# A change to a kernel

A Trainium2 kernel in Tile. Each change is traced through the code before it is run; then its result is given, and at the end why.

## The reference

~~~python
import jax, jax.numpy as jnp
from jax import lax
import numpy as np
D_MODEL = 1024
BATCH = 1
SEQ = 1024
DEPTH = 1
CHUNK = 64
HG_HEADS = 8
HG_DK = 64
HG_DV = 64
HG_WIDTH = HG_HEADS * HG_DK
CONV_WIDTH = 512
CONV_K = 3
N_BRANCH = 2
PEER_HEADS = 8
PEER_NKEYS = 128
PEER_N = PEER_NKEYS * PEER_NKEYS
PEER_QDIM = 256
PEER_HALF = PEER_QDIM // 2
PEER_TOPK = 16
PEER_BLOCK = 128
EPS = 1e-6
IN_SPLITS = [HG_WIDTH] * 4 + [CONV_WIDTH] * 3 + [N_BRANCH * D_MODEL]
IN_COLS = sum(IN_SPLITS)
kernel_name = "hybrid_hgrn2_shortconv_peer_block"
def rmsnorm(x, g):
    xf = x.astype(jnp.float32)
    y = xf * lax.rsqrt(jnp.mean(xf * xf, axis=-1, keepdims=True) + EPS)
    return (y * g.astype(jnp.float32)).astype(x.dtype)
def hgrn2_chunkwise(q, k, log_f, v):
    b_, s_, h_, dk = q.shape
    dv = v.shape[-1]
    nc = s_ // CHUNK
    def to_chunks(t):
        return t.astype(jnp.float32).reshape(b_, nc, CHUNK, h_, t.shape[-1]).transpose(1, 0, 3, 2, 4)
    qc, kc, fc, vc = to_chunks(q), to_chunks(k), to_chunks(log_f), to_chunks(v)
    causal = jnp.tril(jnp.ones((CHUNK, CHUNK), dtype=bool))
    def step(state, inp):
        q_, k_, lf, v_ = inp
        b = jnp.cumsum(lf, axis=-2)
        b_last = b[..., -1:, :]
        o_inter = jnp.einsum('bhtd,bhde->bhte', q_ * jnp.exp(b), state)
        rel = jnp.where(causal[:, :, None], b[..., :, None, :] - b[..., None, :, :], -jnp.inf)
        scores = jnp.einsum('bhtd,bhsd,bhtsd->bhts', q_, k_, jnp.exp(rel))
        o = o_inter + jnp.einsum('bhts,bhse->bhte', scores, v_)
        new_state = (jnp.exp(b_last[..., 0, :])[..., None] * state
                     + jnp.einsum('bhsd,bhse->bhde', k_ * jnp.exp(b_last - b), v_))
        return new_state, o
    s0 = jnp.zeros((b_, h_, dk, dv), jnp.float32)
    _, o = lax.scan(step, s0, (qc, kc, fc, vc))
    return o.transpose(1, 0, 3, 2, 4).reshape(b_, s_, h_, dv)
def causal_depthwise_conv(u, w):
    c = u.shape[-1]
    return lax.conv_general_dilated(
        u, w[:, None, :].astype(u.dtype), window_strides=(1,), padding=[(CONV_K - 1, 0)],
        dimension_numbers=('NWC', 'WIO', 'NWC'), feature_group_count=c)
def peer_ffn(h, w_query, keys1, keys2, expert_u, expert_v):
    b_, s_, d = h.shape
    t = b_ * s_
    hf = h.reshape(t, d)
    q = (hf @ w_query).reshape(t, PEER_HEADS, 2, PEER_HALF)
    s1 = jnp.einsum('thc,hnc->thn', q[:, :, 0], keys1)
    s2 = jnp.einsum('thc,hnc->thn', q[:, :, 1], keys2)
    v1, i1 = lax.top_k(s1, PEER_TOPK)
    v2, i2 = lax.top_k(s2, PEER_TOPK)
    cand_s = (v1[..., :, None] + v2[..., None, :]).reshape(t, PEER_HEADS, PEER_TOPK * PEER_TOPK)
    cand_i = (i1[..., :, None] * PEER_NKEYS + i2[..., None, :]).reshape(t, PEER_HEADS, PEER_TOPK * PEER_TOPK)
    top_s, top_pos = lax.top_k(cand_s, PEER_TOPK)
    idx = jnp.take_along_axis(cand_i, top_pos, axis=-1)
    gate = jax.nn.softmax(top_s.astype(jnp.float32), axis=-1).astype(h.dtype)
    nb = t // PEER_BLOCK
    def block(args):
        hb, ib, gb = args
        act = jax.nn.gelu(jnp.einsum('thkd,td->thk', expert_u[ib], hb), approximate=False)
        return jnp.einsum('thk,thkd->td', gb * act, expert_v[ib])
    out = lax.map(block, (hf.reshape(nb, PEER_BLOCK, d),
                          idx.reshape(nb, PEER_BLOCK, PEER_HEADS, PEER_TOPK),
                          gate.reshape(nb, PEER_BLOCK, PEER_HEADS, PEER_TOPK)))
    return out.reshape(b_, s_, d)
def setup_inputs(seed: int = 0) -> dict:
    key = jax.random.key(seed)
    ks = jax.random.split(key, 18)
    f32 = jnp.float32
    nrm = lambda k, shape, scale: jax.random.normal(k, shape, f32) * scale
    gain = lambda k, shape: 1.0 + 0.02 * jax.random.normal(k, shape, f32)
    return {
        "x": jax.random.normal(ks[0], (BATCH, SEQ, D_MODEL), f32),
        "norm_mix_g": gain(ks[1], (DEPTH, D_MODEL)),
        "w_in": nrm(ks[2], (DEPTH, D_MODEL, IN_COLS), D_MODEL ** -0.5),
        "hg_lb_logits": nrm(ks[3], (DEPTH + 1, HG_WIDTH), 0.1),
        "hg_out_norm_g": gain(ks[4], (DEPTH, HG_WIDTH)),
        "conv_w": nrm(ks[5], (DEPTH, CONV_K, CONV_WIDTH), CONV_K ** -0.5),
        "w_branch_hg": nrm(ks[6], (DEPTH, HG_WIDTH, D_MODEL), HG_WIDTH ** -0.5),
        "w_branch_conv": nrm(ks[7], (DEPTH, CONV_WIDTH, D_MODEL), CONV_WIDTH ** -0.5),
        "w_out": nrm(ks[8], (DEPTH, D_MODEL, D_MODEL), D_MODEL ** -0.5),
        "norm_ffn_g": gain(ks[9], (DEPTH, D_MODEL)),
        "peer_w_query": nrm(ks[10], (DEPTH, D_MODEL, PEER_HEADS * PEER_QDIM), D_MODEL ** -0.5),
        "peer_keys1": nrm(ks[11], (DEPTH, PEER_HEADS, PEER_NKEYS, PEER_HALF), PEER_HALF ** -0.5),
        "peer_keys2": nrm(ks[12], (DEPTH, PEER_HEADS, PEER_NKEYS, PEER_HALF), PEER_HALF ** -0.5),
        "peer_u": nrm(ks[13], (DEPTH, PEER_N, D_MODEL), D_MODEL ** -0.5),
        "peer_v": nrm(ks[14], (DEPTH, PEER_N, D_MODEL), PEER_HEADS ** -0.5),
        "norm_final_g": gain(ks[15], (D_MODEL,)),
    }
def reference(x, norm_mix_g, w_in, hg_lb_logits, hg_out_norm_g, conv_w, w_branch_hg,
              w_branch_conv, w_out, norm_ffn_g, peer_w_query, peer_keys1, peer_keys2,
              peer_u, peer_v, norm_final_g):
    b_, s_, _ = x.shape
    lb_all = jnp.cumsum(jax.nn.softmax(hg_lb_logits.astype(jnp.float32), axis=0), axis=0)
    split_at = list(np.cumsum(IN_SPLITS)[:-1])
    for l in range(DEPTH):
        h = rmsnorm(x, norm_mix_g[l])
        proj = h @ w_in[l]
        hq, hf, hi, hg, cb, cc, ch, gates = jnp.split(proj, split_at, axis=-1)
        lb = lb_all[l]
        q = jax.nn.silu(hq.astype(jnp.float32)) * (HG_DK ** -0.5)
        sig = jax.nn.sigmoid(hf.astype(jnp.float32))
        forget = lb + (1.0 - lb) * sig
        k = 1.0 - forget
        log_f = jnp.log(forget)
        rs = lambda t: t.reshape(b_, s_, HG_HEADS, -1)
        o = hgrn2_chunkwise(rs(q), rs(k), rs(log_f), rs(hi))
        o = o * lax.rsqrt(jnp.mean(o * o, axis=-1, keepdims=True) + EPS)
        o = o * hg_out_norm_g[l].astype(jnp.float32).reshape(HG_HEADS, HG_DV)
        y_a = (o.reshape(b_, s_, HG_WIDTH) * jax.nn.silu(hg.astype(jnp.float32))).astype(x.dtype)
        y_b = cb * causal_depthwise_conv(cc * ch, conv_w[l])
        g_a, g_b = jnp.split(jax.nn.sigmoid(gates), 2, axis=-1)
        merged = g_a * (y_a @ w_branch_hg[l]) + g_b * (y_b @ w_branch_conv[l])
        x = x + merged @ w_out[l]
        x = x + peer_ffn(rmsnorm(x, norm_ffn_g[l]), peer_w_query[l], peer_keys1[l],
                         peer_keys2[l], peer_u[l], peer_v[l])
    return rmsnorm(x, norm_final_g)
_drawn_inputs = setup_inputs
def setup_inputs(seed=0):
    import zlib
    import numpy as np
    out = dict(_drawn_inputs(seed))
    spreads = {}
    factors = {'hg_lb_logits': 4.449,
     'hg_out_norm_g': 11.979,
     'norm_final_g': 23.435,
     'norm_ffn_g': 10.985}
    for name, (base, spread) in spreads.items():
        noise = np.random.default_rng([zlib.crc32(name.encode()), seed]).standard_normal(out[name].shape)
        drawn = base * np.exp(spread * noise) if base else spread * noise
        out[name] = __import__('jax').numpy.asarray(drawn.astype(out[name].dtype))
    for name, factor in factors.items():
        out[name] = (out[name] * factor).astype(out[name].dtype)
    return out
~~~

## The kernel

This version passes the check below. Parts that the changes do not touch are left out, as marked.

~~~python
import contextlib
import types
import numpy as np
import concourse.bacc as bacc
import concourse.bass as bass
import concourse.tile as tile
from concourse import mybir
from concourse.bass_utils import run_bass_kernel_spmd
F32 = mybir.dt.float32
F32R = mybir.dt.float32r
BF16 = mybir.dt.bfloat16
F16 = mybir.dt.float16
I32 = mybir.dt.int32
U32 = mybir.dt.uint32
AF = mybir.ActivationFunctionType
ALU = mybir.AluOpType
AX = mybir.AxisListType
PSUM = bass.MemoryType.PSUM
DRAM = bass.MemoryType.DRAM
P = 128
D = 1024
KK = D // P
TOKENS = 1024
GROUP = 256
CHUNK = 64
HALF = CHUNK // 2
PAIRS = 4
HEADS = 8
TOPK = 16
PICKS = HEADS * TOPK
NKEYS = 128
LEVELS = (32, 16, 8, 4, 2, 1)
EPS = 1e-6
RSQRT_MAGIC = 1597463007.0
BQ, BF, BG, BCB, BCC, BCH, BGA, BGB = 0, 4, 12, 16, 20, 24, 28, 36
NB = [TOPK // (a + 1) for a in range(TOPK)]
OFF = np.concatenate([[0], np.cumsum(NB)[:-1]]).astype(int).tolist()
NCAND = int(sum(NB))
ITEM = {F32: 4, F32R: 4, U32: 4, I32: 4, F16: 2, BF16: 2}
ALWAYS = {"z": (112, 163.5), "g": (300, 325)}
MIXER = {"w": (0, 24), "h0": (24, 32), "h1": (32, 40), "yy": (40, 48), "y": (48, 80), "o": (80, 88), "a": (200, 224.75)}
EXPERTS = {"v": (0, 24), "raw": (24, 32), "s1": (32, 40), "s0": (40, 48), "ht": (48, 80), "e0": (80, 88),
           "e1": (216, 224), "ph": (200, 216)}
TB = 32
DENSE = range(2, 6)
BY_ROW = (0, 1, 6, 7)
IN_PSUM = 3
RUSH = 5.4
ROWS_AT_ONCE = 4
T_REC, T_GATES, T_W, T_POST, T_FRONT, T_PICK = 92.0, 6.4, 55.0, 92.0, 170.0, 10.89
T_SOON, T_ROWS, ROW_STEP = 300.0, 1e4, 7.5
FROM = 2
T_GB, T_FIRST = 27, 40.0
ROW_STEPS, T_DENSE = 290, 1330.0
LEV, GRAM, STATE, MERGE, NORM, PICK, SPREAD, OUT = 11.55, 1.944, 0.864, 4.752, 3.24, 31.25, 1.296, 3.24
def zipped(a, b, every):
    n = 0
    for _ in a:
        yield
        n += 1
        if n % every == 0:
            next(b, None)
            yield
    run_all(b)
def chain(*gens):
    for g in gens:
        yield from g
def run_all(g):
    for _ in g:
        pass
def halves(ap, ln):
    r = ap.rearrange(f"p {'j ' * (len(ap.shape) - 2)}(a two l) -> p {'j ' * (len(ap.shape) - 2)}a two l", two=2, l=ln)
    return r[..., 0, :], r[..., 1, :]
def vector_time(ins):
    n = max(int(np.prod([c for _, c in list(x.ap)[1:]])) for x in (*ins.ins, *ins.outs) if hasattr(x, "ap"))
    return .06 + n / 960
def tensor_time(ins):
    n = int(np.prod([c for _, c in list(ins.outs[0].ap)[1:]]))
    return max(n, 64) * (4 if ins.ins[0].dtype == F32 else 1) / 2400
class Ring:
    def __init__(self, layer, at):
        self.layer, self.at, self.i = layer, list(at), 0
    def take(self, dims, dtype=F32):
        self.i += 1
        return self.layer.view(self.at[(self.i - 1) % len(self.at)], dims, dtype)
    def more(self, at):
        j = self.i % len(self.at)
        self.at, self.i = [*at, *self.at[j:], *self.at[:j]], 0
class Layer:
    def __init__(self, tc, a, out):
        self.tc, self.nc, self.a, self.out = tc, tc.nc, a, out
        self.idx, self.gate, self.pt = {}, {}, {}
        self.clock, self.live = 0, []
        self.mixed = self.merged = self.posted = self.picked = -1
        self.row_steps, self.stop = 0, False
    def view(self, kb, dims, dtype=F32):
        n = int(np.prod(dims)) * ITEM[dtype]
        region, (lo, hi) = next((r, b) for r, b in self.regions.items() if b[0] <= kb < b[1])
        at = round((kb - lo) * 256)
        assert n % 4 == 0 and at + n // 4 <= (hi - lo) * 256, (kb, dims)
        v = self.mem[region][:, at:at + n // 4]
        if dtype is not F32:
            v = v.bitcast(dtype)
        if len(dims) == 1:
            return v
        names = "abcd"[:len(dims)]
        return v.rearrange(f"p ({' '.join(names)}) -> p {' '.join(names)}", **dict(zip(names, dims)))
    def ring(self, kb, size, n=1):
        return Ring(self, kb if isinstance(kb, (list, tuple)) else [kb + size * j for j in range(n)])
    @contextlib.contextmanager
    def fresh(self, name, side="left"):
        with self.tc.tile_pool(name="mem_" + name, bufs=1, side=side) as self.pools[name]:
            self.region(name)
            yield
    def region(self, name):
        lo, hi = self.regions[name]
        self.mem[name] = self.pools[name].tile([P, round((hi - lo) * 256)], F32, tag="mem_" + name, name="mem_" + name)
    def place(self):
        r, M = self.ring, types.SimpleNamespace()
        M.h, M.big = (24, 32), (112, 128)
        M.y, M.yh = 40, 44
        M.xs, M.gmix_kb = r(200, 4, 2), 208
        M.f0, M.f1, M.fu = r(212, 1), r(213, 1), r(214, 1.125)
        M.lev = r(48, 8, 2)
        M.t0, M.t1, M.qs, M.k, M.b, M.hgs = (r(64 + i, 1) for i in range(6))
        M.kb, M.sc = r(70, .5, 2), r(71, .5, 2)
        M.sq, M.hr = r(72, 1), r(73, 1)
        M.v_kb, M.gm, M.u = 74, r(76, 2), r(78, 1.125)
        M.gffn_kb, M.ms, M.xr = 216, r(152, 1, 2), r(144, 2, 2)
        M.s, M.qt, M.kr = r(144, 1, 4), r(148, 1, 2), r(162, .5, 2)
        M.pt_kb = 154
        M.stage, M.ix_kb = r(200, 16), 163
        M.o, M.q = r((80, 84, 220), 4), r((56, 60), 4)
        return M
    def place_picks(self, q):
        r, M, at = self.ring, types.SimpleNamespace(), self.M.big[q]
        M.top_kb, M.topi_kb = at, at + 2
        M.pr, M.fi, M.ci = r(at + 4, 3.25), r(at + 4, 1), r(at + 7.25, 1.625)
        M.cv, M.eq, M.tvp = r(at + 8.875, 1.625), r(at + 8.875, 1.625), r(at + 10.5, .5, 2)
        M.gt, M.pf, M.xf = r(at + 11.5, .5), r(at + 12, .5), r(at + 12.5, .5)
        M.xu, M.i12 = r(at + 13, 1), r(at + 14, 1)
        return M
    def place_dense(self):
        r, M = self.ring, types.SimpleNamespace()
        M.wide = (48, 64)
        M.vhl, M.ph = r(0, 8, 3), r(200, 2, 8)
        M.whi, M.wlo, M.whi_more, M.wlo_more = r(40, 2, 2), r(44, 2, 2), (32, 34), (36, 38)
        M.xe = M.vraw = r(112, 4, 2)
        M.acc_kb = 120
        M.wt, M.ga, M.wraw = r(144, 8, 2), r((124, 126, 160), 2), r(24, 4, 2)
        M.rows = (80, 84, 216, 220)
        return M
    def ps(self):
        return self.psum.tile([P, 512], F32, tag="ps", name="ps")
    def rsqrt(self, out, ms, n):
        v = self.nc.vector
        y = self.small.tile([P, n], F32, tag="rs_y", name="rs_y")
        t = self.small.tile([P, n], F32, tag="rs_t", name="rs_t")
        v.tensor_scalar(y.bitcast(I32), ms.bitcast(I32), -0.5, RSQRT_MAGIC, op0=ALU.mult, op1=ALU.add)
        for i in range(3):
            v.scalar_tensor_tensor(t, y, -0.5, ms, op0=ALU.mult, op1=ALU.mult)
            v.tensor_tensor(t, t, y, op=ALU.mult)
            v.scalar_tensor_tensor(out if i == 2 else y, t, 1.5, y, op0=ALU.add, op1=ALU.mult)
    def rstd(self, xs):
        nc, n = self.nc, len(xs)
        ms = self.small.tile([P, n], F32, tag="ms", name="ms")
        r = self.small.tile([P, n], F32, tag="rstd", name="rstd")
        junk = self.small.tile([P, D], F32, tag="rest", name="junk", bufs=1)
        for i, x in enumerate(xs):
            nc.scalar.activation(junk, x, AF.Square, accum_out=ms[:, i:i + 1])
        nc.vector.tensor_scalar(ms, ms, 1.0 / D, EPS, op0=ALU.mult, op1=ALU.add)
        self.rsqrt(r, ms, n)
        return [r[:, i:i + 1] for i in range(n)]
    def split(self, hi, lo, src):
        self.nc.scalar.activation(hi, src, AF.Copy)
        self.nc.vector.tensor_tensor(lo, src, hi.bitcast(F32), op=ALU.subtract)
    def block(self, src, dims):
        raw = self.wraw.take(dims)
        self.nc.sync.dma_start(raw, src)
        return raw
    def whole(self, w, act, k, n):
        ps = self.ps()[:, :n]
        for kk in range(k):
            self.nc.tensor.matmul(ps, w[:, kk, :], act[:, kk, :], start=kk == 0, stop=kk == k - 1)
        return ps
    def transpose_whole(self, dst, src, t):
        for q in range(2):
            ps = self.ps()
            for j in range(4):
                kk = 4 * q + j
                self.nc.tensor.transpose(ps[:, j * P:(j + 1) * P], src[:, kk * P:(kk + 1) * P], self.ident)
            self.nc.scalar.copy(dst[:, 4 * q:4 * q + 4, t * P:(t + 1) * P], ps.rearrange("p (k t) -> p k t", k=4))
    def weights(self, src, dims):
        rows, cols = dims
        raw, step = self.wraw.take(dims), 512 // cols
        self.nc.sync.dma_start(raw, src)
        w = []
        for i in range(0, rows, step):
            hi, lo = self.whi.take([step, cols], F32R), self.wlo.take([step, cols], F32R)
            self.split(hi, lo, raw[:, i:i + step, :])
            w += [(hi[:, j, :], lo[:, j, :]) for j in range(step)]
        return w
    def mm3(self, ps, lhs, rhs, first, last, **kw):
        (lh, ll), (rh, rl) = lhs, rhs
        mm = self.nc.tensor.matmul
        mm(ps, lh, rh, start=first, stop=False, **kw)
        mm(ps, lh, rl, start=False, stop=False, **kw)
        mm(ps, ll, rh, start=False, stop=last, **kw)
    def proj(self, w, act, k, n):
        ps, mm = self.ps()[:, :n], self.nc.tensor.matmul
        for kk in range(k):
            for part in range(2):
                mm(ps, w[kk][0], act[part][:, kk, :], start=kk == part == 0, stop=False)
            if kk % ROWS_AT_ONCE == ROWS_AT_ONCE - 1:
                for j in range(kk - ROWS_AT_ONCE + 1, kk + 1):
                    mm(ps, w[j][1], act[0][:, j, :], start=False, stop=j == k - 1)
        return ps
    def transpose_split(self, dst, src, t):
        for q in range(2):
            ps = self.ps()
            for j in range(4):
                kk = 4 * q + j
                self.nc.tensor.transpose(ps[:, j * P:(j + 1) * P], src[:, kk * P:(kk + 1) * P], self.ident)
            v = ps.rearrange("p (k t) -> p k t", k=4)
            sl = (slice(None), slice(4 * q, 4 * q + 4), slice(t * P, (t + 1) * P))
            self.split(dst[0][sl], dst[1][sl], v)
    def build(self):
        tc = self.tc
        nt = TOKENS // P
        with (
            tc.tile_pool(name="const", bufs=1) as self.const,
            tc.tile_pool(name="small", bufs=2) as self.small,
            tc.tile_pool(name="picks", bufs=1) as self.picks,
            tc.tile_pool(name="mem_z", bufs=1) as pool_z,
            tc.tile_pool(name="mem_g", bufs=1) as pool_g,
            tc.tile_pool(name="dram", bufs=1, space=DRAM) as self.dram,
            tc.tile_pool(name="psum", bufs=8, space=PSUM) as self.psum,
        ):
# ... lines 239 to 242 left out
            self.x2d = [self.dram.tile([P, D], F32, tag=f"x2d{t}", name=f"x2d{t}") for t in range(nt)]
            self.h2d = [self.dram.tile([P, D], F32, tag=f"h2d{t}", name=f"h2d{t}") for t in range(nt)]
            self.schedule()
    def schedule(self):
        nd, last = len(DENSE) * P, self.place_dense()
        self.wd = self.dram.tile([nd // TB, P, NKEYS, TB], F32, tag="wd", name="wd")
        self.wraw = self.ring(0, 4, 6)
        self.M = M = self.place()
        self.rows = self.ring(300, 4, 4)
        rows = self.gather(BY_ROW)
        with contextlib.ExitStack() as parts:
            for name in ("w", "h0", "h1", "yy", "y", "o"):
                parts.enter_context(self.fresh(name))
            parts.enter_context(self.fresh("a", side="right"))
            self.gmix, self.gffn = self.view(M.gmix_kb, [D]), self.view(M.gffn_kb, [D])
            self.nc.sync.dma_start(self.gmix, self.a["norm_mix_g"].broadcast_to([P, D]))
            G = [types.SimpleNamespace(no=g, n0=GROUP * g, q=g % 2, ready=False, conv=False) for g in range(TOKENS // GROUP)]
            run_all(self.front(G[0], self.first_norm(G[0])))
            self.nc.sync.dma_start(self.gffn, self.a["norm_ffn_g"].broadcast_to([P, D]))
            for g in G:
                must = [(self.recurrence(g), T_REC), (self.gates_b(g), T_GB), (self.gates_a(g), T_GATES)]
                more = []
                if g.no:
                    must.append((self.post(G[g.no - 1]), T_SOON if g.no == 1 else T_POST))
                    more.append((self.picks_of(G[g.no - 1]), T_PICK))
                if g.no + 1 < len(G):
                    nxt = G[g.no + 1]
                    more.append((self.front(nxt, list(self.first_norm(nxt))), T_FRONT if g.no else T_FIRST))
                if g.no == 1:
                    more.append((self.paced(rows), T_ROWS))
                if g.no == FROM:
                    M.lev = self.ring(48, 8)
                    more.append((self.all_gates(DENSE, G[3]), T_W))
                self.together(must, more)
            self.together([(self.post(G[3]), T_POST)], [], True)
        self.regions = ALWAYS | EXPERTS
        with contextlib.ExitStack() as parts:
            for name in ("v", "raw", "s1", "s0", "ht", "e0"):
                parts.enter_context(self.fresh(name))
            for name in ("e1", "ph"):
                parts.enter_context(self.fresh(name, side="right"))
            self.whi, self.wlo, self.wraw = last.whi, last.wlo, last.wraw
            self.rows.more(last.rows)
            self.interleave(zipped(self.dense(last, DENSE[0] * P, nd), self.picks_of(G[3]), 4), rows)
            run_all(rows)
    def paced(self, rows):
        while 0 not in self.idx:
            yield 1
        while not self.stop:
            last = next(i for i in reversed(self.traced()) if i.engine == mybir.EngineType.DVE)
            with self.tc.issue_after(last):
                next(rows)
            self.row_steps += 1
            yield ROW_STEP
    def traced(self):
        return self.nc.cur_bb.bb.instructions
    def together(self, must, more, to_end=False):
        for x in self.live:
            if x.total < T_ROWS:
                x.total = RUSH * x.total
        new = [types.SimpleNamespace(g=g, total=total, done=0, wake=0) for g, total in (*must, *more)]
        self.live += new
        must = [x for x in self.live if x.total < T_ROWS] if to_end else new[:len(must)]
        while any(x in must for x in self.live):
            ready = [x for x in self.live if x.wake <= self.clock]
            if not ready:
                self.clock = min(x.wake for x in self.live)
                continue
            x = min(ready, key=lambda x: x.done / x.total)
            at = len(self.traced())
            pause = next(x.g, "end")
            pe = sum(tensor_time(i) for i in self.traced()[at:] if i.engine == mybir.EngineType.PE)
            self.clock += pe
            x.done += pe + .2
            x.wake = self.clock
            if pause == "end":
                self.live = [y for y in self.live if y is not x]
            else:
                x.wake = self.clock + (pause or 0)
    def interleave(self, main, rows):
        done = 0.0
        at = len(self.traced())
        left, all_pe = ROW_STEPS - self.row_steps, T_DENSE
        m = 0
        for _ in main:
            new = self.traced()[at:]
            at += len(new)
            done += sum(tensor_time(i) for i in new if i.engine == mybir.EngineType.PE)
            mine = [i for i in new if i.engine == mybir.EngineType.DVE]
            due = int(left * done / all_pe) - m
            if due > 0 and mine:
                with self.tc.issue_after(mine[-1]):
                    for _ in range(due):
                        next(rows, None)
                        m += 1
                at = len(self.traced())
    def constants(self):
        nc, a, c = self.nc, self.a, self.const
        def load(name, shape):
            t = c.tile(shape, F32, tag="c_" + name, name="c_" + name)
            nc.sync.dma_start(t, a[name])
            return t
# ... lines 345 to 347 left out
        self.keep = c.tile([P, GROUP], BF16, tag="keep", name="keep")
# ... lines 349 to 351 left out
        self.iota_x = c.tile([P, NCAND], F16, tag="iota_x", name="iota_x")
# ... lines 353 to 357 left out
        self.eps = c.tile([P, 1], F32, tag="eps", name="eps")
        nc.vector.memset(self.eps, EPS)
        m = c.tile([P, PAIRS], F32, tag="lb_m", name="lb_m")
        e = c.tile([P, PAIRS, 2], F32, tag="lb_e", name="lb_e")
        s = c.tile([P, PAIRS], F32, tag="lb_s", name="lb_s")
        self.lb = c.tile([P, PAIRS], F32, tag="lb", name="lb")
        self.oml = c.tile([P, PAIRS], F32, tag="oml", name="oml")
# ... lines 365 to 369 left out
        nc.vector.tensor_tensor(self.lb, e[:, :, 0], s, op=ALU.mult)
        nc.vector.tensor_scalar(self.oml, self.lb, -1.0, 1.0, op0=ALU.mult, op1=ALU.add)
        self.carry = c.tile([P, 4, 2], F32, tag="carry", name="carry")
        nc.vector.memset(self.carry, 0.0)
        self.state = []
        for p in range(PAIRS):
            two = [c.tile([P, P], F32, tag=f"st{p}{i}", name=f"st{p}{i}") for i in range(2)]
            for s_ in two:
                nc.vector.memset(s_, 0.0)
            self.state.append(two)
    def first_norm(self, G):
        nc, a, M = self.nc, self.a, self.M
        xs = [M.xs.take([D]) for _ in range(2)]
        for t, x in enumerate(xs):
            nc.sync.dma_start(x, a["x"][G.n0 + t * P:G.n0 + (t + 1) * P, :])
        for x, r in zip(xs, self.rstd(xs)):
            nc.vector.scalar_tensor_tensor(x, x, r, self.gmix, op0=ALU.mult, op1=ALU.mult)
            yield x
    def front(self, G, xs):
        nc, M, n = self.nc, self.M, GROUP
        G.ready = G.conv = False
        while G.no > 1 and self.posted < G.no - 2:
            yield 1
        G.h = h = self.view(M.h[G.q], [KK, n])
        G.y = y = self.view(M.y, [4, n])
        for t, x in enumerate(xs):
            self.transpose_whole(h, x, t)
            yield
        G.ready = True
        while self.mixed < G.no - 1:
            yield 1
        for j in range(4):
            cc = self.whole(self.w_in(BCC + j), h, KK, n)
            ccs = M.f0.take([n])
            nc.scalar.copy(ccs, cc[:, :n])
            ch = self.whole(self.w_in(BCH + j), h, KK, n)
            u = M.fu.take([n + 2])
            nc.vector.tensor_copy(u[:, 0:2], self.carry[:, j, :])
            nc.vector.tensor_tensor(u[:, 2:], ccs, ch[:, :n], op=ALU.mult)
            nc.vector.tensor_copy(self.carry[:, j, :], u[:, n:n + 2])
            yield
            cb = self.whole(self.w_in(BCB + j), h, KK, n)
            s = M.f1.take([n])
            nc.scalar.activation(s, u[:, 0:n], AF.Copy, scale=self.convw[:, j, 0:1])
            for i in (1, 2):
                nc.vector.scalar_tensor_tensor(s, u[:, i:i + n], self.convw[:, j, i:i + 1], s,
                                               op0=ALU.mult, op1=ALU.add)
            nc.vector.tensor_tensor(y[:, j, :], s, cb[:, :n], op=ALU.mult)
            yield
        G.conv = True
    def w_in(self, blk):
        return self.block(self.a["w_in"][blk], [KK, P])
    def gates_b(self, G):
        nc, M, n = self.nc, self.M, GROUP
        while self.picked < G.no - 2 or not G.conv:
            yield 1
        G.mb = self.view(M.big[G.q], [KK, n])
        for c in range(8):
            gp = self.whole(self.w_in(BGB + c), G.h, KK, n)
            sg = M.u.take([n])
            nc.scalar.activation(sg, gp[:, :n], AF.Sigmoid)
            m = self.whole(self.block(self.a["w_conv"][c], [4, P]), G.y, 4, n)
            nc.vector.tensor_tensor(G.mb[:, c, :], sg, m[:, :n], op=ALU.mult)
            yield
        self.mixed = G.no
    def gates_a(self, G):
        nc, n = self.nc, GROUP
        while self.picked < G.no - 2:
            yield 1
        G.sga = self.view(self.M.big[G.q] + 8, [KK, n])
        for c in range(8):
            gp = self.whole(self.w_in(BGA + c), G.h, KK, n)
            nc.scalar.activation(G.sga[:, c, :], gp[:, :n], AF.Sigmoid)
            yield
    def recurrence(self, G):
        nc, M, n, w = self.nc, self.M, GROUP, self.w_in
        while not G.ready:
            yield 1
        h = G.h
        G.yh = y = self.view(M.yh, [4, n])
        nt = n // P
        v = self.view(M.v_kb, [nt, 2 * P])
        for p in range(PAIRS):
            fp = self.whole(w(BF + p), h, KK, n)
            k, b, fg = M.k.take([n]), M.b.take([n]), M.t1.take([n])
            nc.scalar.activation(fg, fp[:, :n], AF.Sigmoid)
            nc.vector.tensor_scalar(fg, fg, self.oml[:, p:p + 1], self.lb[:, p:p + 1], op0=ALU.mult, op1=ALU.add)
            nc.vector.tensor_scalar(k, fg, -1.0, 1.0, op0=ALU.mult, op1=ALU.add)
            nc.scalar.activation(fg, fg, AF.Ln)
            nc.vector.tensor_tensor_scan(b, self.keep[:, :n], fg, 0.0, op0=ALU.mult, op1=ALU.add)
            yield
            qp = self.whole(w(BQ + p), h, KK, n)
            sg = M.t0.take([n])
            nc.scalar.activation(sg, qp[:, :n], AF.Sigmoid)
            qs = M.qs.take([n])
            nc.vector.scalar_tensor_tensor(qs, qp[:, :n], 0.125, sg, op0=ALU.mult, op1=ALU.mult)
            yield
            lv, el = self.decays(qs, k, b)
            since = self.clock
            gp = self.whole(w(BG + p), h, KK, n)
            hgs = M.hgs.take([n])
            nc.scalar.activation(hgs, gp[:, :n], AF.Sigmoid)
            nc.vector.tensor_tensor(hgs, hgs, gp[:, :n], op=ALU.mult)
            yield
            if p % 2 == 0:
                vps = [self.ps() for _ in range(nt)]
                for kh in range(2):
                    wv = self.block(self.a["w_v"][p // 2, kh], [4, 2 * P])
                    for t in range(nt):
                        tk = slice(t * P, (t + 1) * P)
                        for i in range(4):
                            kk = 4 * kh + i
                            nc.tensor.matmul(vps[t][:, :2 * P], h[:, kk, tk], wv[:, i, :],
                                             start=kk == 0, stop=kk == KK - 1)
                    yield
                for t in range(nt):
                    nc.scalar.copy(v[:, t, :], vps[t][:, :2 * P])
            yield max(since + LEV - self.clock, 0)
            while self.merged < G.no - 1:
                yield 1
            yield from self.chunks(p, lv, el, qs, k, v[:, :, (p % 2) * P:(p % 2) * P + P], hgs, y)
    def post(self, G):
        nc, a, M, n = self.nc, self.a, self.M, GROUP
        nt, n0 = n // P, G.n0
        mg = self.view(M.h[G.q], [KK, n])
        for c in range(8):
            m = self.whole(self.block(a["w_hg"][c], [4, P]), G.yh, 4, n)
            s = M.ms.take([n])
            nc.vector.tensor_tensor(s, G.sga[:, c, :], m[:, :n], op=ALU.mult)
            nc.gpsimd.tensor_tensor(mg[:, c, :], s, G.mb[:, c, :], op=ALU.add)
            yield
        self.merged = G.no
        yield MERGE
        x2 = self.view(M.big[G.q], [nt, D])
        for half in range(2):
            pst = [self.ps() for _ in range(nt)]
            cols = slice(512 * half, 512 * half + 512)
            for q in range(2):
                for kh in range(2):
                    wo = self.block(a["w_out"][2 * half + q, kh], [4, 2 * P])
                    for t in range(nt):
                        tk = slice(t * P, (t + 1) * P)
                        for i in range(4):
# ... lines 513 to 515 left out
                    yield
            for t in range(nt):
                xr = M.xr.take([512])
                nc.sync.dma_start(xr, a["x"][n0 + t * P:n0 + (t + 1) * P, cols])
                nc.vector.tensor_tensor(x2[:, t, cols], pst[t], xr, op=ALU.add)
            yield
        h2 = self.view(M.big[G.q] + 8, [nt, D])
        ht = self.view(M.h[G.q], [KK, n])
        for t, r in enumerate(self.rstd([x2[:, t, :] for t in range(nt)])):
            nc.sync.dma_start(self.x2d[n0 // P + t], x2[:, t, :])
            nc.vector.scalar_tensor_tensor(h2[:, t, :], x2[:, t, :], r, self.gffn, op0=ALU.mult, op1=ALU.mult)
            nc.sync.dma_start(self.h2d[n0 // P + t], h2[:, t, :])
        yield NORM
        for t in range(nt):
            self.transpose_whole(ht, h2[:, t, :], t)
            yield
        G.mem = mem = self.place_picks(G.q)
        G.top = top = self.view(mem.top_kb, [nt, 2 * HEADS, TOPK])
        G.topi = topi = self.view(mem.topi_kb, [nt, 2 * HEADS, TOPK], U32)
        todo = []
        def scores(c, qt):
            kr = M.kr.take([NKEYS])
            nc.sync.dma_start(kr, a["keys"][c])
            sp = self.ps()
            for t in range(nt):
                tk = slice(t * P, (t + 1) * P)
                nc.tensor.matmul(sp[:, tk], qt[:, tk], kr, start=True, stop=True)
            s = M.s.take([n])
            nc.scalar.copy(s, sp[:, :n])
            todo.extend((top[:, t, c, :], topi[:, t, c, :], s[:, t * P:(t + 1) * P]) for t in range(nt))
            if len(todo) == 8:
                self.top16(todo)
                todo.clear()
        last = None
        for c in range(2 * HEADS):
            qp = self.whole(self.block(a["w_query"][c], [KK, P]), ht, KK, n)
            qt = M.qt.take([n])
            nc.scalar.copy(qt, qp[:, :n])
            if last:
                scores(*last)
            last = c, qt
            yield
        scores(*last)
        self.posted = G.no
    def picks_of(self, G):
        while self.posted < G.no:
            yield 1
        for t in range(GROUP // P):
            yield from self.pick(G.n0 // P + t, G.top[:, t], G.topi[:, t], G.mem)
        self.picked = G.no
    def decays(self, qs, k, b):
        nc, m = self.nc, GROUP
        lv = self.M.lev.take([8, m])
        for li, ln in enumerate(LEVELS):
            b0, b1 = halves(b, ln)
            e0, e1 = halves(lv[:, li, :], ln)
            mid = b0[:, :, ln - 1:ln].broadcast_to([P, m // (2 * ln), ln])
            nc.gpsimd.tensor_tensor(e0, mid, b0, op=ALU.subtract)
            nc.gpsimd.tensor_tensor(e1, b1, mid, op=ALU.subtract)
        bc = b.rearrange("p (c l) -> p c l", l=CHUNK)
        ec = lv[:, 6, :].rearrange("p (c l) -> p c l", l=CHUNK)
        nc.gpsimd.tensor_tensor(ec, bc[:, :, CHUNK - 1:CHUNK].broadcast_to([P, m // CHUNK, CHUNK]), bc,
                                op=ALU.subtract)
        nc.scalar.activation(lv[:, 0:7, :], lv[:, 0:7, :], AF.Exp)
        nc.scalar.activation(lv[:, 7, :], b, AF.Exp)
        el = self.small.tile([P, m // CHUNK], F32, tag="el", name="el")
        nc.scalar.activation(el, bc[:, :, CHUNK - 1], AF.Exp)
        for li, ln in enumerate(LEVELS):
            e0, e1 = halves(lv[:, li, :], ln)
            k0, _ = halves(k, ln)
            _, q1 = halves(qs, ln)
            nc.vector.tensor_tensor(e0, e0, k0, op=ALU.mult)
            nc.vector.tensor_tensor(e1, e1, q1, op=ALU.mult)
        nc.vector.tensor_tensor(lv[:, 6, :], lv[:, 6, :], k, op=ALU.mult)
        nc.vector.tensor_tensor(lv[:, 7, :], lv[:, 7, :], qs, op=ALU.mult)
        return lv, el
    def chunks(self, p, lv, el, qs, k, v, hgs, y):
        nc, M, m = self.nc, self.M, GROUP
        ops = [self.ps(), self.ps()]
        for t in range(m // P):
            gps = []
            for j in range(2):
                hd = slice(CHUNK * j, CHUNK * j + CHUNK)
                gp = self.ps()
                gps.append(gp)
                for c in range(2):
                    cols = slice(t * P + c * CHUNK, t * P + c * CHUNK + CHUNK)
                    rows = slice(CHUNK * c, CHUNK * c + CHUNK)
                    for li, ln in enumerate(LEVELS):
                        _, q1 = halves(lv[hd, li, cols], ln)
                        nc.tensor.matmul(gp[rows, li * HALF:(li + 1) * HALF].rearrange("p (a l) -> p a l", l=ln),
                                         lv[hd, li, cols], q1, start=True, stop=True, skip_group_check=True)
                    nc.tensor.matmul(gp[rows, 6 * HALF:8 * HALF], k[hd, cols], qs[hd, cols],
                                     start=True, stop=True, skip_group_check=True)
            kt = self.ps()
            nc.tensor.transpose(kt[:, :P], lv[:, 6, t * P:(t + 1) * P], self.ident)
            kb = M.kb.take([P])
            nc.scalar.copy(kb, kt[:, :P])
            gm, sc = M.gm.take([2, 4 * CHUNK]), M.sc.take([2, CHUNK])
            for j, gp in enumerate(gps):
                nc.vector.tensor_tensor(gm[:, j, :], gp[:, :4 * CHUNK], self.masks, op=ALU.mult)
            for li, ln in enumerate(LEVELS):
                s0, s1 = halves(sc, ln)
                before = halves(gm[:, :, 6 * HALF:], ln)
                part = gm[:, :, li * HALF:(li + 1) * HALF].rearrange("p j (a l) -> p j a l", l=ln)
                if li == 0:
                    nc.scalar.copy(s0, before[0])
                nc.vector.tensor_tensor(s1, s1 if li else before[1], part, op=ALU.add)
            yield GRAM
            for c in range(2):
# ... lines 626 to 628 left out
                o = ops[c][:, t * CHUNK:(t + 1) * CHUNK]
                nc.tensor.matmul(o, s_old, lv[:, 7, cols], start=True, stop=False, skip_group_check=True)
                kv = self.ps()
                for j in range(2):
                    hd = slice(CHUNK * j, CHUNK * j + CHUNK)
                    nc.tensor.matmul(o[hd, :], v[rows, t, hd], sc[rows, j, :], start=False, stop=True,
                                     skip_group_check=True)
                    nc.tensor.matmul(kv[hd, :CHUNK], kb[rows, hd], v[rows, t, hd], start=True, stop=True,
                                     skip_group_check=True)
                last = t * (P // CHUNK) + c
                for j in range(2):
                    hd = slice(CHUNK * j, CHUNK * j + CHUNK)
                    nc.vector.scalar_tensor_tensor(s_new[hd, hd], s_old[hd, hd], el[hd, last:last + 1],
                                                   kv[hd, :CHUNK], op0=ALU.mult, op1=ALU.add)
                self.state[p].reverse()
# ... lines 644 to 650 left out
        mp = self.ps()
        nc.tensor.matmul(mp[:, :m], self.headmean, sq, start=True, stop=True)
        r, t_ = M.hr.take([m]), M.sq.take([m])
        nc.scalar.activation(r, mp[:, :m], AF.Ln, bias=self.eps)
# ... lines 655 to 664 left out
    def top16(self, rows):
        v = self.nc.vector
        width = rows[0][2].shape[-1]
        rest = self.small.tile([P, D], F32, tag="rest", name="rest", bufs=1)
        rest = rest.rearrange("p (i n) -> p i n", i=8)[:, :, :width]
        for val, _, src in rows:
            v.max(val[:, 0:8], src)
        for i, (val, _, src) in enumerate(rows):
            v.match_replace(rest[:, i, :], val[:, 0:8], src, -3.4028234e38)
        for i, (val, _, _) in enumerate(rows):
            v.max(val[:, 8:16], rest[:, i, :])
        for val, pos, src in rows:
            v.max_index(pos[:, 0:8], val[:, 0:8], src)
        for i, (val, pos, _) in enumerate(rows):
            v.max_index(pos[:, 8:16], val[:, 8:16], rest[:, i, :])
    def pick(self, tile_no, top, topi, mem):
# ... lines 681 to 688 left out
        for dst, src in ((cv, v1), (ci, i1)):
            for a_ in range(9):
                wd = NB[a_] if a_ < 8 else 8
                first = src[:, 0, :, a_:a_ + (1 if a_ < 8 else 8)]
                second = src[:, 1, :, 0:NB[a_]]
                if a_ < 8:
                    first = first.broadcast_to([P, HEADS, wd])
                else:
                    second = second.broadcast_to([P, HEADS, wd])
                nc.vector.tensor_tensor(dst[:, :, OFF[a_]:OFF[a_] + wd], first, second, op=ALU.add)
# ... lines 699 to 702 left out
        if for_gather:
            gate = self.picks.tile([P, HEADS, TOPK], F32, tag=f"gate{tile_no}", name="gate")
        else:
            gate = mem.gt.take([HEADS, TOPK])
        nc.vector.tensor_tensor(gate, tv, tv[:, :, 0:1].broadcast_to([P, HEADS, TOPK]), op=ALU.subtract)
        nc.scalar.activation(tv, gate, AF.Exp)
        sm = self.small.tile([P, HEADS], F32, tag="sm", name="sm")
# ... lines 710 to 725 left out
        if for_gather:
            idx = self.picks.tile([P, PICKS], U32, tag=f"idx{tile_no}", name="idx")
# ... lines 728 to 736 left out
        ps = self.ps()
        for i, src in enumerate((i12[:, 1], i12[:, 0], gate)):
            self.tc.keep_in_program_order(nc.tensor.transpose(ps[:, i * P:(i + 1) * P], src, self.ident))
        pt = self.view(self.M.pt_kb + 2 * DENSE.index(tile_no), [2, P, 2, 2], F16)
        keys, gates = pt[:, 0], pt[:, 1]
        for i in range(2):
# ... lines 743 to 748 left out
    def gather(self, tiles):
        nc, a = self.nc, self.a
        BLK = 32
# ... lines 752 to 754 left out
        def fetch(table, t, k):
            r = self.rows.take([D])
            nc.gpsimd.indirect_dma_start(out=r, out_offset=None, in_=a[table],
                                         in_offset=bass.IndirectOffsetOnAxis(ap=self.idx[t][:, k:k + 1], axis=0))
            return r
        def begin(t):
            h2 = self.view(316, [D])
            nc.sync.dma_start(h2, self.h2d[t])
            st[t] = [h2, None, wts.take([PICKS])]
        def finish(t):
            _, acc, _ = st.pop(t)
            gain = self.rows.take([D])
            nc.sync.dma_start(gain, a["norm_final_g"].broadcast_to([P, D]))
            self.last_norm(acc, gain, t)
# ... lines 769 to 800 left out
    def last_norm(self, x, gain, t):
        nc = self.nc
        r, = self.rstd([x])
        nc.vector.scalar_tensor_tensor(x, x, r, gain, op0=ALU.mult, op1=ALU.mult)
        nc.sync.dma_start(self.out[t * P:(t + 1) * P, :], x)
    def all_gates(self, tiles, last):
        nc, M = self.nc, self.M
        T = 8
        while not last.conv:
            yield 1
        ix = self.view(M.ix_kb, [NKEYS], F16)
        nc.vector.tensor_copy(ix, self.iota)
        ix = ix.rearrange("p (k d) -> p k d", d=2).unsqueeze(1).broadcast_to([P, 2 * T, NKEYS // 2, 2])
        todo = []
        def spread():
            o, q, dst, out = todo.pop(0)
            for h in range(2):
                ps = self.ps()
                for j in range(4):
                    tk = 4 * h + j
                    for i in range(2):
                        mm = nc.tensor.matmul(ps[:, j * P:(j + 1) * P], o[:, tk, 0, :], q[:, tk, i, :],
                                              start=i == 0, stop=i == 1)
                        if i == j == 0:
                            self.tc.keep_in_program_order(mm)
                nc.scalar.copy(dst[:, :, 4 * h:4 * h + 4].rearrange("p a t -> p t a"),
                               ps.rearrange("p (t a) -> p t a", t=4))
            if out:
                nc.sync.dma_start(*out)
                yield OUT
        for i_, t in enumerate(tiles):
            while t not in self.pt:
                yield 1
            pt = self.pt[t]
            for tb in range(P // TB):
                stage = M.stage.take([NKEYS, TB])
                for u in range(0, TB, T):
                    keys, gates = pt[:, 0, tb * TB + u:tb * TB + u + T], pt[:, 1, tb * TB + u:tb * TB + u + T]
                    o, q = M.o.take([T, 2, NKEYS], F16), M.q.take([T, 2, NKEYS], F16)
                    nc.vector.tensor_tensor(o.rearrange("p t i (k d) -> p (t i) k d", d=2), ix,
                                            keys.rearrange("p t i d -> p (t i) d").unsqueeze(2)
                                            .broadcast_to([P, 2 * T, NKEYS // 2, 2]), op=ALU.is_equal)
                    first = o[:, :, 1, :].rearrange("p t (k d) -> p t k d", d=2)
                    nc.vector.tensor_tensor(q.rearrange("p t i (k d) -> p t i k d", d=2),
                                            first.unsqueeze(2).broadcast_to([P, T, 2, NKEYS // 2, 2]),
                                            gates.unsqueeze(3).broadcast_to([P, T, 2, NKEYS // 2, 2]), op=ALU.mult)
                    yield SPREAD if todo else 0
                    if todo:
                        yield from spread()
                    todo.append((o, q, stage[:, :, u:u + T],
                                 (self.wd[i_ * (P // TB) + tb], stage) if u + T == TB else None))
        yield SPREAD
        yield from spread()
    def dense(self, M, n0, n):
        nc, a = self.nc, self.a
        nt = n // P
# ... lines 857 to 872 left out
        def second(c):
            raw, vp[c] = M.vraw.take([D]), M.vhl.take([2, D], F32R)
            nc.sync.dma_start(raw, a["peer_v"][c * P:(c + 1) * P, :])
            self.split(vp[c][:, 0], vp[c][:, 1], raw)
        w4 = {}
        def gates(i):
            w4[i] = M.wt.take([n // TB, 4, TB])
            nc.sync.dma_start(w4[i], self.wd[:, :, 4 * i:4 * i + 4, :].rearrange("b p k t -> p b k t"))
# ... lines 881 to 885 left out
        def in_psum(t, c):
            tk = slice(t * P, (t + 1) * P)
            for i, k in ((0, 0), (0, 1), (1, 0)):
                for hf in range(2):
                    nc.tensor.matmul(acc[t][hf], pp[c][i][:, tk], vp[c][:, k, 512 * hf:512 * hf + 512],
                                     start=c == 0 and i == 0 and k == 0,
                                     stop=c == NKEYS - 1 and i == 1)
        def in_sbuf(b, s, hf):
            tk = slice((IN_PSUM + s) * P, (IN_PSUM + s + 1) * P)
            cols = slice(512 * hf, 512 * hf + 512)
            ps = self.ps()
            for c in (2 * b, 2 * b + 1):
                self.mm3(ps, (pp[c][0][:, tk], pp[c][1][:, tk]), (vp[c][:, 0, cols], vp[c][:, 1, cols]),
                         c % 2 == 0, c % 2 == 1)
            nc.vector.tensor_tensor(acc_s[:, s, cols], acc_s[:, s, cols], ps, op=ALU.add)
# ... lines 901 to 948 left out
def blocks(w, cols=P, rows=None):
    k, c = w.shape
    rows = rows or k
    b = w.reshape(k // rows, rows // P, P, c // cols, cols).transpose(3, 0, 2, 1, 4)
    return b[:, 0] if rows == k else b
def shape_constants():
# ... lines 955 to 960 left out
    return {
        "ident": np.eye(P, dtype=np.float32),
        "masks": np.tile(masks, (2, 1)),
        "headmean": np.kron(np.eye(2), np.full((CHUNK, CHUNK), 1.0 / CHUNK)).astype(np.float32),
        "iota": np.tile(np.arange(NKEYS, dtype=np.float32), (P, 1)),
# ... lines 966 to 969 left out
    w_in = i["w_in"][0]
# ... lines 971 to 991 left out
def kernel(**inputs):
    arrays = lay_out(inputs)
    shape = np.asarray(inputs["x"]).shape
    nc = bacc.Bacc("TRN2", target_bir_lowering=False, num_devices=1)
    a = {k: nc.dram_tensor("in_" + k, v.shape, mybir.dt.from_np(v.dtype), kind="ExternalInput").ap()
         for k, v in arrays.items()}
    out = nc.dram_tensor("out", (TOKENS, D), F32, kind="ExternalOutput").ap()
# ... lines 999 to 1003 left out
~~~

## The check

Each version is built for the chip and then run in the instruction-level simulator with its race detector on. The run must end, and the outputs must be finite and agree with the reference within bounds. A version can fail by a data race, a semaphore race, a deadlock, NaN or inf, wrong values, a read of memory that it has not written, or a refusal by the build. The simulator fills memory that was never written with NaN and refuses most reads of bytes that still belong to an earlier tile. Tile gives a tile its slot at its first write; tiles of one tag take their slots in the order in which the code first writes them, while other ready work may be reordered; a deadlock over slots is found when the kernel is built.

## Change 1, to the kernel above

~~~diff
--- before.py
+++ after.py
@@ -21,6 +21,7 @@
 D = 1024
 KK = D // P
 TOKENS = 1024
+GROUPS = (128, 128, 256, 256, 256)
 GROUP = 256
 CHUNK = 64
 HALF = CHUNK // 2
@@ -49,7 +50,7 @@
 ROWS_AT_ONCE = 4
 T_REC, T_GATES, T_W, T_POST, T_FRONT, T_PICK = 92.0, 6.4, 55.0, 92.0, 170.0, 10.89
 T_SOON, T_ROWS, ROW_STEP = 300.0, 1e4, 7.5
-FROM = 2
+FROM = 3
 T_GB, T_FIRST = 27, 40.0
 ROW_STEPS, T_DENSE = 290, 1330.0
 LEV, GRAM, STATE, MERGE, NORM, PICK, SPREAD, OUT = 11.55, 1.944, 0.864, 4.752, 3.24, 31.25, 1.296, 3.24
@@ -256,25 +257,29 @@
             parts.enter_context(self.fresh("a", side="right"))
             self.gmix, self.gffn = self.view(M.gmix_kb, [D]), self.view(M.gffn_kb, [D])
             self.nc.sync.dma_start(self.gmix, self.a["norm_mix_g"].broadcast_to([P, D]))
-            G = [types.SimpleNamespace(no=g, n0=GROUP * g, q=g % 2, ready=False, conv=False) for g in range(TOKENS // GROUP)]
+            G = [types.SimpleNamespace(no=g, n=n, n0=sum(GROUPS[:g]), q=(len(GROUPS) + g) % 2, share=n / GROUP, ready=False, conv=False)
+                 for g, n in enumerate(GROUPS)]
+            end = G[-1]
             run_all(self.front(G[0], self.first_norm(G[0])))
             self.nc.sync.dma_start(self.gffn, self.a["norm_ffn_g"].broadcast_to([P, D]))
             for g in G:
-                must = [(self.recurrence(g), T_REC), (self.gates_b(g), T_GB), (self.gates_a(g), T_GATES)]
+                must = [(self.recurrence(g), T_REC * g.share), (self.gates_b(g), T_GB * g.share),
+                        (self.gates_a(g), T_GATES * g.share)]
                 more = []
                 if g.no:
-                    must.append((self.post(G[g.no - 1]), T_SOON if g.no == 1 else T_POST))
-                    more.append((self.picks_of(G[g.no - 1]), T_PICK))
+                    old = G[g.no - 1]
+                    must.append((self.post(old), (T_SOON if g.no == 1 else T_POST) * old.share))
+                    more.append((self.picks_of(old), T_PICK * old.share))
                 if g.no + 1 < len(G):
                     nxt = G[g.no + 1]
-                    more.append((self.front(nxt, list(self.first_norm(nxt))), T_FRONT if g.no else T_FIRST))
+                    more.append((self.front(nxt, list(self.first_norm(nxt))), (T_FRONT if g.no else T_FIRST) * nxt.share))
                 if g.no == 1:
                     more.append((self.paced(rows), T_ROWS))
                 if g.no == FROM:
                     M.lev = self.ring(48, 8)
-                    more.append((self.all_gates(DENSE, G[3]), T_W))
+                    more.append((self.all_gates(DENSE, end), T_W))
                 self.together(must, more)
-            self.together([(self.post(G[3]), T_POST)], [], True)
+            self.together([(self.post(end), T_POST)], [], True)
         self.regions = ALWAYS | EXPERTS
         with contextlib.ExitStack() as parts:
             for name in ("v", "raw", "s1", "s0", "ht", "e0"):
@@ -283,7 +288,7 @@
                 parts.enter_context(self.fresh(name, side="right"))
             self.whi, self.wlo, self.wraw = last.whi, last.wlo, last.wraw
             self.rows.more(last.rows)
-            self.interleave(zipped(self.dense(last, DENSE[0] * P, nd), self.picks_of(G[3]), 4), rows)
+            self.interleave(zipped(self.dense(last, DENSE[0] * P, nd), self.picks_of(end), 4), rows)
             run_all(rows)
     def paced(self, rows):
         while 0 not in self.idx:
@@ -379,14 +384,14 @@
             self.state.append(two)
     def first_norm(self, G):
         nc, a, M = self.nc, self.a, self.M
-        xs = [M.xs.take([D]) for _ in range(2)]
+        xs = [M.xs.take([D]) for _ in range(G.n // P)]
         for t, x in enumerate(xs):
             nc.sync.dma_start(x, a["x"][G.n0 + t * P:G.n0 + (t + 1) * P, :])
         for x, r in zip(xs, self.rstd(xs)):
             nc.vector.scalar_tensor_tensor(x, x, r, self.gmix, op0=ALU.mult, op1=ALU.mult)
             yield x
     def front(self, G, xs):
-        nc, M, n = self.nc, self.M, GROUP
+        nc, M, n = self.nc, self.M, G.n
         G.ready = G.conv = False
         while G.no > 1 and self.posted < G.no - 2:
             yield 1
@@ -420,7 +425,7 @@
     def w_in(self, blk):
         return self.block(self.a["w_in"][blk], [KK, P])
     def gates_b(self, G):
-        nc, M, n = self.nc, self.M, GROUP
+        nc, M, n = self.nc, self.M, G.n
         while self.picked < G.no - 2 or not G.conv:
             yield 1
         G.mb = self.view(M.big[G.q], [KK, n])
@@ -433,7 +438,7 @@
             yield
         self.mixed = G.no
     def gates_a(self, G):
-        nc, n = self.nc, GROUP
+        nc, n = self.nc, G.n
         while self.picked < G.no - 2:
             yield 1
         G.sga = self.view(self.M.big[G.q] + 8, [KK, n])
@@ -442,7 +447,7 @@
             nc.scalar.activation(G.sga[:, c, :], gp[:, :n], AF.Sigmoid)
             yield
     def recurrence(self, G):
-        nc, M, n, w = self.nc, self.M, GROUP, self.w_in
+        nc, M, n, w = self.nc, self.M, G.n, self.w_in
         while not G.ready:
             yield 1
         h = G.h
@@ -489,7 +494,7 @@
                 yield 1
             yield from self.chunks(p, lv, el, qs, k, v[:, :, (p % 2) * P:(p % 2) * P + P], hgs, y)
     def post(self, G):
-        nc, a, M, n = self.nc, self.a, self.M, GROUP
+        nc, a, M, n = self.nc, self.a, self.M, G.n
         nt, n0 = n // P, G.n0
         mg = self.view(M.h[G.q], [KK, n])
         for c in range(8):
@@ -543,7 +548,7 @@
             s = M.s.take([n])
             nc.scalar.copy(s, sp[:, :n])
             todo.extend((top[:, t, c, :], topi[:, t, c, :], s[:, t * P:(t + 1) * P]) for t in range(nt))
-            if len(todo) == 8:
+            if len(todo) == 4 * nt:
                 self.top16(todo)
                 todo.clear()
         last = None
@@ -560,11 +565,11 @@
     def picks_of(self, G):
         while self.posted < G.no:
             yield 1
-        for t in range(GROUP // P):
+        for t in range(G.n // P):
             yield from self.pick(G.n0 // P + t, G.top[:, t], G.topi[:, t], G.mem)
         self.picked = G.no
     def decays(self, qs, k, b):
-        nc, m = self.nc, GROUP
+        nc, m = self.nc, b.shape[-1]
         lv = self.M.lev.take([8, m])
         for li, ln in enumerate(LEVELS):
             b0, b1 = halves(b, ln)
@@ -590,7 +595,7 @@
         nc.vector.tensor_tensor(lv[:, 7, :], lv[:, 7, :], qs, op=ALU.mult)
         return lv, el
     def chunks(self, p, lv, el, qs, k, v, hgs, y):
-        nc, M, m = self.nc, self.M, GROUP
+        nc, M, m = self.nc, self.M, qs.shape[-1]
         ops = [self.ps(), self.ps()]
         for t in range(m // P):
             gps = []
~~~

### Trace

1. Hunks, in order.
 - `GROUPS = (128, 128, 256, 256, 256)`: five groups, summing to 1024.
 - `FROM` 2→3: when `M.lev` shrinks and `all_gates` starts.
 - `schedule`: each group gets `n`, `n0`, `q=(5+g)%2` and `share`; totals are scaled; `end` replaces `G[3]`.
 - `first_norm`: `G.n // P` slots of the two-slot ring `M.xs` (200, 204).
 - `front`, `gates_b`, `gates_a`, `recurrence`, `post`: `n` from `G.n`.
 - `scores`: `top16` is called at `4 * nt` rows.
 - `picks_of`: `G.n // P` tiles.
 - `decays`, `chunks`: `m` from the operand shape.

2. Index arithmetic. n0 = 0, 128, 256, 512, 768. Tiles are g0:{0}, g1:{1}, g2:{2,3}, g3:{4,5}, g4:{6,7}. q = 1,0,1,0,1. Together the groups cover all eight tiles once. `G.n0 // P + t` gives the right row blocks for `x2d` and `h2d`. DENSE tiles 2..5 fall in g2 and g3, and BY_ROW tiles in the rest.

3. Does the parity of the last group matter? The dense phase places `xe` at 112–120, `acc_kb` at 120 and `ga` at 124, 126 and 160, while `picks_of(end)` is still running. `end.q` is 1, so its picks occupy 128–144, clear of those and of `wt` at 144. g3 has q=0 (112–128). Its picks must finish first, and the closing `together(..., True)` puts every live generator below `T_ROWS` in `must`. The offset 5 in `q` gives the parity that is needed.

4. View sizes at n=128. `h` is 8·128·4 = 4 KiB in an 8 KiB region, `y` and `yh` 2 KiB each, `mb` and `sga` 4 KiB, `lev` 4 KiB in an 8 KiB slot, `fu` 130 floats. The views never grow. `el` is [P,2] or [P,4] under one tag; a tag's slot is sized to its largest tile. `rstd` already takes one-element lists from `last_norm`.

5. Chunk arithmetic at m=128. `keep[:, :n]` covers two 64-token chunks. `halves` with ln=32 splits 128 into two blocks of 2·32. In `chunks`, t runs only 0, c is 0 and 1, `last = t * 2 + c` is 0 and 1, and `el` has two columns. `ops[c][:, 0:64]` is used. `mp[:, :m]` receives 128 columns. State reversal happens per chunk, so `self.state[p]` continues correctly across groups. The lines between the loop and `mp`, and the final normalisation, are left out; the printed names there all follow `m`.

6. Does `top16` still see live scores? `M.s` has four slots. At nt=1 each `scores` call adds one row. With the old threshold of 8, slots would be reused before reading; at 4 rows the flush comes after c=3,7,11,15, exactly when the ring is full. At nt=2 it is 8 rows over four slots, as before. Sixteen calls leave no remainder. `rest` is viewed as eight blocks of 128, so four rows fit.

7. The `xs` ring. g0 takes 200, g1 takes 204, g2, g3 and g4 take both. `list(self.first_norm(nxt))` is traced eagerly when the next `together` is assembled. If an earlier `front` has not transposed its `x` by then, the data is replaced: wrong values. `front` is in `more`, not `must`, so this needs its own check.
 - g1: `front` has no wait before the transpose for `G.no` = 1. Its ratio starts at 0, so it runs in the first round of g0, long before g2's norm.
 - g2: it waits for `posted >= 0`. `post(G[0])` has total 150 for about 61 units, ending near ratio 0.41, well before the other musts.
 - g3: it waits for `posted >= 1`, and now a later `first_norm(G[4])` exists, which the old four groups lacked at this place. `post(G[1])` has total 46 for about 61, ending near 1.33; `recurrence(G[2])` about 101/92 = 1.1.

8. Which must ends last in the g=2 round? `gates_a(G[2])` makes 64 fp32 matmuls of 256 columns, 0.427 each: 27.3 plus 1.6 over total 6.4, or ratio 4.5. `gates_b` ends near 43/27 = 1.6. The minimum ratio is chosen, so `gates_a` still has several steps of 3.6 left when `post(G[1])` ends, even though sleeps of the others give it an occasional turn. Polling only raises its ratio and defers it more. `front(G[3])` polls every 1 unit with a ratio far below 1, so its two transposes are traced before `gates_a` ends. The overwrite is therefore traced after the reads, and Tile orders it.

9. Reuse of `h` and `big`. `front` waits `posted >= G.no - 2`; `gates_b` and `gates_a` wait `picked >= G.no - 2`; `chunks` wait `merged >= G.no - 1` before `yh` is rewritten; the conv part waits `mixed >= G.no - 1` before `y`. All are by group number, with two alternating slots for `h` and `big`, so five groups work as four did.

10. `FROM` = 3. At g=3, `recurrence(G[2])` has ended, being in `must`, so no live `lev` sits at 56–64 when `M.q` takes it. `all_gates` waits `last.conv` for `end`, whose `front` is started in that same round. After that nothing uses `xs`, `gmix`, `f0`, `f1` or `fu`, and `stage` may take 200–216. `pt` slots for tiles 2..5 are at 154–162. Picks of g3 come in the g=4 round, so its wait on `self.pt` ends.

11. Do rushed totals reach `T_ROWS`? `front(G[4])` goes 170→918→4957 at worst, `all_gates` 55→297→1604. Both stay below 1e4, so the closing round still includes them.

12. The row gather. `paced` waits only for tile 0; now `idx[1]` and `h2d[1]` come a group later. From steps 7 and 8, rows start roughly 60 units before the g=1 round ends, and tile 1's picks come about 250 plus 50 units into g=2: near 360 units, or 48 row steps of 7.5. `ROW_STEPS` 290 over four tiles suggests about 72 steps for tile 0. The gather's own order and any wait in it are left out, so this cannot be settled; the printed pace leaves room.

13. Weighing. No new engine operand is illegal, since only lengths shrink. Slots, ring counts and waits follow the group number. The riskiest new access is `first_norm(G[4])` overwriting g3's `x` at 200/204, closed by the total `T_GATES * g.share`, which makes `gates_a` end after `post` and so after `front(G[3])` has transposed. The residual risk is tile 1 in the unseen gather. The forecast is a pass.

Verdict before the run: it passes the check (chance of passing: 80 in 100).

### Result

The version passed the check.

## Why change 1 passed

A near version produced NaN or inf:

~~~text
NonfiniteError: mem_z_75 has 50 nan elements, 0.048828125%
~~~

From that version to this one:

~~~diff
--- before.py
+++ after.py
@@ -258,5 +258,5 @@
             self.gmix, self.gffn = self.view(M.gmix_kb, [D]), self.view(M.gffn_kb, [D])
             self.nc.sync.dma_start(self.gmix, self.a["norm_mix_g"].broadcast_to([P, D]))
-            G = [types.SimpleNamespace(no=g, n=n, n0=sum(GROUPS[:g]), q=g % 2, share=n / GROUP, ready=False, conv=False)
+            G = [types.SimpleNamespace(no=g, n=n, n0=sum(GROUPS[:g]), q=(len(GROUPS) + g) % 2, share=n / GROUP, ready=False, conv=False)
                  for g, n in enumerate(GROUPS)]
             end = G[-1]
~~~

The easiest place to break is the overlap of the last group's picks with the dense phase: `zipped(self.dense(...), self.picks_of(end), 4)`. By the code, `place_dense` puts `M.xe = M.vraw` at 112 to 120, `acc_kb` at 120, and two `ga` slots at 124 and 126. All of this lies in the q=0 block of `M.big = (112, 128)`. `place_picks` puts the last group's pick buffers inside the 16 KiB that start at `M.big[q]`, and `post` stores `top` and `topi` in its first 4 KiB. The last group must therefore have q=1.

With five groups, `q=g % 2` gives the last one 0. `second` then loads `peer_v` rows over `top` and `topi` while the picks still need them. Tile orders accesses to one tile but does not preserve a value that the code overwrites. `q=(len(GROUPS) + g) % 2` gives 1, so the picks sit at 128 to 144, below `wt` at 144.

The near version differs only in that expression, and its message names `mem_z`, the region holding these blocks. Fifty NaN at 0.048828125% mean 102400 elements, or 128 by 800. `NCAND` is 50, so 800 is 2·8·50, which likely points to the picks of one head. The exact instruction is not printed. The earlier four-group kernel was protected because its last group, 3, has q=1.

On a chip. No chip run of this version is shown, and a pass in the simulator leaves that open.

The trace in hindsight. Step 3 decided it: it found that the dense buffers lie in the 112 block and that the offset of 5 sends the last group to 128. Step 13 ranked the `first_norm(G[4])` overwrite as riskiest instead; that order rests on the trace's estimates of tensor time, and the pass is consistent with it. Step 12 rested on left-out gather lines and a rough pace of 48 steps; the pass is consistent with it but does not settle that pace. Step 5 also leaned on unseen lines of `chunks`, and the pass bears them out for 128-token groups.

To carry over. When a change alters the number of groups that alternate between two memory blocks, check which block the last group lands in, and whether the next phase has already laid its own buffers there.
